# Reordering the kernel tail: the last expert's activation transposes and the interleaving of the gate products with the x2 transposes

A Trainium2 kernel in raw Bass, reviewed for correctness before it was run.

## The reference

~~~python
import jax, jax.numpy as jnp
from jax import lax
import numpy as np
D_MODEL = 1024
BATCH = 1
SEQ = 512
DEPTH = 1
DEC_BATCH = 8
DEC_SEQ = 4
PAST_LEN = 4096
PAGE_SIZE = 128
MIX_WIDTH = D_MODEL
POOL_WIDTH = MIX_WIDTH // 2
POOL_WINDOWS = (2, 4, 8, 16)
POOL_GROUPS = len(POOL_WINDOWS)
POOL_GROUP_DIM = POOL_WIDTH // POOL_GROUPS
POOL_BUF = max(POOL_WINDOWS) - 1
SGU_WIDTH = MIX_WIDTH - POOL_WIDTH
SGU_HEADS = 4
SGU_HEAD_DIM = SGU_WIDTH // SGU_HEADS
CHUNK = 128
IN_WIDTH = POOL_WIDTH + 2 * SGU_WIDTH
N_EXPERTS = 32
TOP_K = 4
D_FF = D_MODEL
SWIGLU_LIMIT = 7.0
SWIGLU_ALPHA = 1.702
MOE_BLOCK = 128
PLE_DIM = 256
RMS_EPS = 1e-6
LN_EPS = 1e-5
kernel_name = "hybrid_pool_sgu_moe_decoder_step"
def rmsnorm(x, g):
    xf = x.astype(jnp.float32)
    y = xf * lax.rsqrt(jnp.mean(xf * xf, axis=-1, keepdims=True) + RMS_EPS)
    return (y * g.astype(jnp.float32)).astype(x.dtype)
def head_layernorm(v, g, b):
    vf = v.astype(jnp.float32)
    mu = jnp.mean(vf, axis=-1, keepdims=True)
    var = jnp.mean(jnp.square(vf - mu), axis=-1, keepdims=True)
    y = (vf - mu) * lax.rsqrt(var + LN_EPS) * g.astype(jnp.float32) + b.astype(jnp.float32)
    return y.astype(v.dtype)
def pool_mix(z, prefix, pos0, w_pool, pool_scale):
    B, L, _ = z.shape
    ext = jnp.concatenate([prefix.astype(z.dtype), z], axis=1)
    cs = jnp.cumsum(ext.astype(jnp.float32), axis=1)
    cs = jnp.pad(cs, ((0, 0), (1, 0), (0, 0)))
    pos = pos0 + jnp.arange(L)
    outs = []
    for g, w in enumerate(POOL_WINDOWS):
        cols = slice(g * POOL_GROUP_DIM, (g + 1) * POOL_GROUP_DIM)
        hi = cs[:, POOL_BUF + 1:POOL_BUF + 1 + L, cols]
        lo = cs[:, POOL_BUF + 1 - w:POOL_BUF + 1 - w + L, cols]
        cnt = jnp.minimum(w, pos + 1).astype(jnp.float32)[None, :, None]
        outs.append((hi - lo) / cnt)
    pooled = jnp.stack(outs, axis=2)
    diff = pooled - z.astype(jnp.float32).reshape(B, L, POOL_GROUPS, POOL_GROUP_DIM)
    y = jnp.einsum('blgc,gcd->blgd', diff.astype(z.dtype), w_pool) * pool_scale
    return y.reshape(B, L, POOL_WIDTH), ext[:, -POOL_BUF:]
def sgu_mix(v, w_s, b_s):
    B, L, H, dh = v.shape
    n_chunks = -(-L // CHUNK)
    pad = n_chunks * CHUNK - L
    vp = jnp.pad(v, ((0, 0), (0, pad), (0, 0), (0, 0))).reshape(B, n_chunks, CHUNK, H, dh)
    mask = jnp.tril(jnp.ones((CHUNK, CHUNK), dtype=bool))
    ws = jnp.where(mask[None], w_s, jnp.zeros_like(w_s))
    mixed = jnp.einsum('hij,bcjhd->bcihd', ws, vp) + b_s.T[None, None, :, :, None]
    return mixed.reshape(B, n_chunks * CHUNK, H, dh)[:, :L]
def mixer(h, pool_prefix, pos0, w_in, w_pool, pool_scale, sgu_ln_g, sgu_ln_b, sgu_w, sgu_b, w_out):
    B, L, _ = h.shape
    z = h @ w_in
    z_pool = z[..., :POOL_WIDTH]
    z_uv = jax.nn.gelu(z[..., POOL_WIDTH:], approximate=False)
    u = z_uv[..., :SGU_WIDTH].reshape(B, L, SGU_HEADS, SGU_HEAD_DIM)
    v = z_uv[..., SGU_WIDTH:].reshape(B, L, SGU_HEADS, SGU_HEAD_DIM)
    a_out, pool_buf = pool_mix(z_pool, pool_prefix, pos0, w_pool, pool_scale)
    v = head_layernorm(v, sgu_ln_g, sgu_ln_b)
    b_out = (u * sgu_mix(v, sgu_w, sgu_b)).reshape(B, L, SGU_WIDTH)
    mix = jnp.concatenate([a_out, b_out], axis=-1) @ w_out
    return mix, pool_buf, v.reshape(B, L, SGU_WIDTH)
def moe(h, w_router, b_router, w_up, b_up, w_down, b_down):
    B, L, D = h.shape
    T = B * L
    x = h.reshape(T, D)
    logits = (x @ w_router + b_router).astype(jnp.float32)
    top_logit, top_idx = lax.top_k(logits, TOP_K)
    top_w = jax.nn.softmax(top_logit, axis=-1).astype(x.dtype)
    A = T * TOP_K
    flat_e = top_idx.reshape(-1)
    flat_tok = jnp.arange(A) // TOP_K
    flat_w = top_w.reshape(-1)
    order = jnp.argsort(flat_e)
    sorted_e = flat_e[order]
    counts = jnp.bincount(flat_e, length=N_EXPERTS)
    padded = (counts + MOE_BLOCK - 1) // MOE_BLOCK * MOE_BLOCK
    pad_end = jnp.cumsum(padded)
    pad_start = pad_end - padded
    sort_start = jnp.cumsum(counts) - counts
    dest = pad_start[sorted_e] + (jnp.arange(A) - sort_start[sorted_e])
    n_blocks = -(-A // MOE_BLOCK) + N_EXPERTS
    n_slots = n_blocks * MOE_BLOCK
    slot_tok = jnp.full((n_slots,), T, dtype=jnp.int32).at[dest].set(flat_tok[order].astype(jnp.int32))
    slot_w = jnp.zeros((n_slots,), x.dtype).at[dest].set(flat_w[order])
    block_e = jnp.minimum(jnp.searchsorted(pad_end, jnp.arange(n_blocks) * MOE_BLOCK, side='right'),
                          N_EXPERTS - 1)
    x_pad = jnp.concatenate([x, jnp.zeros((1, D), x.dtype)], axis=0)
    xb = x_pad[slot_tok].reshape(n_blocks, MOE_BLOCK, D)
    def expert_block(args):
        xe, e = args
        gu = xe @ w_up[e] + b_up[e]
        glu = jnp.minimum(gu[:, :D_FF], SWIGLU_LIMIT)
        lin = jnp.clip(gu[:, D_FF:], -SWIGLU_LIMIT, SWIGLU_LIMIT)
        act = glu * jax.nn.sigmoid(SWIGLU_ALPHA * glu) * (lin + 1.0)
        return act @ w_down[e] + b_down[e]
    yb = lax.map(expert_block, (xb, block_e))
    y = jnp.zeros((T + 1, D), x.dtype).at[slot_tok].add(yb.reshape(n_slots, D) * slot_w[:, None])
    return y[:T].reshape(B, L, D)
def layer(x, p, pool_prefix, pos0, norm_mix, w_in, w_pool, pool_scale, sgu_ln_g, sgu_ln_b,
          sgu_w, sgu_b, w_out, norm_ffn, w_router, b_router, w_up, b_up, w_down, b_down,
          w_ple_gate, w_ple_proj):
    mix, pool_buf, v = mixer(rmsnorm(x, norm_mix), pool_prefix, pos0, w_in, w_pool, pool_scale,
                             sgu_ln_g, sgu_ln_b, sgu_w, sgu_b, w_out)
    x = x + mix
    x = x + moe(rmsnorm(x, norm_ffn), w_router, b_router, w_up, b_up, w_down, b_down)
    x = x + jax.nn.sigmoid(x @ w_ple_gate) * (p.astype(x.dtype) @ w_ple_proj)
    return x, pool_buf, v
def setup_inputs(seed: int = 0) -> dict:
    key = jax.random.key(seed)
    ks = jax.random.split(key, 32)
    f32 = jnp.float32
    nrm = lambda k, shape, scale: jax.random.normal(k, shape, f32) * scale
    return {
        "x_prompt": nrm(ks[0], (BATCH, SEQ, D_MODEL), 1.0),
        "x_sample": nrm(ks[1], (DEC_BATCH, DEC_SEQ, D_MODEL), 1.0),
        "state_pool": nrm(ks[2], (DEPTH, DEC_BATCH, POOL_BUF, POOL_WIDTH), 1.0),
        "p_prompt": nrm(ks[3], (DEPTH, BATCH, SEQ, PLE_DIM), 1.0),
        "p_sample": nrm(ks[4], (DEPTH, DEC_BATCH, DEC_SEQ, PLE_DIM), 1.0),
        "norm_mix": 1.0 + nrm(ks[5], (DEPTH, D_MODEL), 0.01),
        "w_in": nrm(ks[6], (DEPTH, D_MODEL, IN_WIDTH), D_MODEL ** -0.5),
        "w_pool": nrm(ks[7], (DEPTH, POOL_GROUPS, POOL_GROUP_DIM, POOL_GROUP_DIM), POOL_GROUP_DIM ** -0.5),
        "pool_scale": 1.0 + nrm(ks[8], (DEPTH, POOL_GROUPS, POOL_GROUP_DIM), 0.1),
        "sgu_ln_g": 1.0 + nrm(ks[9], (DEPTH, SGU_HEADS, SGU_HEAD_DIM), 0.01),
        "sgu_ln_b": nrm(ks[10], (DEPTH, SGU_HEADS, SGU_HEAD_DIM), 0.01),
        "sgu_w": nrm(ks[11], (DEPTH, SGU_HEADS, CHUNK, CHUNK), CHUNK ** -0.5),
        "sgu_b": 1.0 + nrm(ks[12], (DEPTH, SGU_HEADS, CHUNK), 0.1),
        "w_out": nrm(ks[13], (DEPTH, MIX_WIDTH, D_MODEL), MIX_WIDTH ** -0.5),
        "norm_ffn": 1.0 + nrm(ks[14], (DEPTH, D_MODEL), 0.01),
        "w_router": nrm(ks[15], (DEPTH, D_MODEL, N_EXPERTS), D_MODEL ** -0.5),
        "b_router": nrm(ks[16], (DEPTH, N_EXPERTS), 0.01),
        "w_up": nrm(ks[17], (DEPTH, N_EXPERTS, D_MODEL, 2 * D_FF), D_MODEL ** -0.5),
        "b_up": nrm(ks[18], (DEPTH, N_EXPERTS, 2 * D_FF), 0.01),
        "w_down": nrm(ks[19], (DEPTH, N_EXPERTS, D_FF, D_MODEL), D_FF ** -0.5),
        "b_down": nrm(ks[20], (DEPTH, N_EXPERTS, D_MODEL), 0.01),
        "w_ple_gate": nrm(ks[21], (DEPTH, D_MODEL, D_MODEL), D_MODEL ** -0.5),
        "w_ple_proj": nrm(ks[22], (DEPTH, PLE_DIM, D_MODEL), PLE_DIM ** -0.5),
        "norm_final": 1.0 + nrm(ks[23], (D_MODEL,), 0.01),
    }
def reference(x_prompt, x_sample, state_pool, p_prompt, p_sample, norm_mix, w_in, w_pool,
              pool_scale, sgu_ln_g, sgu_ln_b, sgu_w, sgu_b, w_out, norm_ffn, w_router, b_router,
              w_up, b_up, w_down, b_down, w_ple_gate, w_ple_proj, norm_final):
    xp, xs = x_prompt, x_sample
    zero_prefix = jnp.zeros((x_prompt.shape[0], POOL_BUF, POOL_WIDTH), x_prompt.dtype)
    pool_p, pool_s, v_s = [], [], []
    for i in range(DEPTH):
        lw = (norm_mix[i], w_in[i], w_pool[i], pool_scale[i], sgu_ln_g[i], sgu_ln_b[i], sgu_w[i],
              sgu_b[i], w_out[i], norm_ffn[i], w_router[i], b_router[i], w_up[i], b_up[i],
              w_down[i], b_down[i], w_ple_gate[i], w_ple_proj[i])
        xp, bp, _ = layer(xp, p_prompt[i], zero_prefix, 0, *lw)
        xs, bs, vs = layer(xs, p_sample[i], state_pool[i], PAST_LEN, *lw)
        pool_p.append(bp)
        pool_s.append(bs)
        v_s.append(vs)
    y_prompt = rmsnorm(xp, norm_final)
    y_sample = rmsnorm(xs, norm_final)
    new_pool_prompt = jnp.stack(pool_p, axis=0)
    new_pool_sample = jnp.stack(pool_s, axis=0)
    new_sgu_v_sample = jnp.stack(v_s, axis=0)
    return (y_prompt, y_sample, new_pool_prompt, new_pool_sample, new_sgu_v_sample)
_drawn_inputs = setup_inputs
def setup_inputs(seed=0):
    import zlib
    import numpy as np
    out = dict(_drawn_inputs(seed))
    spreads = {}
    factors = {'sgu_ln_g': 19.588,
     'sgu_ln_b': 65.024,
     'b_up': 8.0,
     'b_down': 59.875,
     'norm_final': 194.799,
     'norm_mix': 2.748,
     'norm_ffn': 10.959,
     'b_router': 8.0}
    for name, (base, spread) in spreads.items():
        noise = np.random.default_rng([zlib.crc32(name.encode()), seed]).standard_normal(out[name].shape)
        drawn = base * np.exp(spread * noise) if base else spread * noise
        out[name] = __import__('jax').numpy.asarray(drawn.astype(out[name].dtype))
    for name, factor in factors.items():
        out[name] = (out[name] * factor).astype(out[name].dtype)
    return out
~~~

## The kernel before

This version passed the check below.

Parts that the change does not touch are left out, as marked.

~~~python
from contextlib import ExitStack
import concourse.bass as bass
from concourse import mybir
F32 = mybir.dt.float32
F32R = mybir.dt.float32r
I32 = mybir.dt.int32
U32 = mybir.dt.uint32
ALU = mybir.AluOpType
ACT = mybir.ActivationFunctionType
AX = mybir.AxisListType
P = 128
RING = 6
SPLIT = 3
UP_CHUNKS = 8
DN_CHUNKS = 4
STEP_CHUNKS = UP_CHUNKS + DN_CHUNKS
POOL_LO = (4, 10)
FIRST_GATHER = 6
NO_ROW = 4096
def build(nc, x_prompt, x_sample, state_pool, p_prompt, p_sample, norm_mix, w_in, w_pool, pool_scale,
          sgu_ln_g, sgu_ln_b, sgu_w, sgu_b, w_out, norm_ffn, w_router, b_router, w_up, b_up, w_down,
          b_down, w_ple_gate, w_ple_proj, norm_final,
          y_prompt, y_sample, new_pool_prompt, new_pool_sample, new_sgu_v):
    SEQ, D = x_prompt.shape[1:]
    DB, DS = x_sample.shape[:2]
    NS = DB * DS
    T = SEQ + NS
    TT = SEQ // P + 1
    LAST = TT - 1
    NT = [P] * LAST + [NS]
    PW = state_pool.shape[3]
    PB = state_pool.shape[2]
    G = PW // P
    WINDOWS = (2, 4, 8, 16)
    KD = D // P
    IN = w_in.shape[2]
    SG = (IN - PW) // 2
    E = w_router.shape[2]
    FF = w_down.shape[2]
    TOPK = 4
    PD = w_ple_proj.shape[1]
    KP = PD // P
    OVER = T * TOPK // P - 1
    NBLK = E + OVER + 2
    LEAD = 16
    SB = LEAD + DS
    EXT = LEAD + SEQ + DB * SB
    NORM_EPS, LN_EPS = 1e-6, 1e-5
    LIMIT, ALPHA = 7.0, 1.702
    xn_dram = nc.dram_tensor("xn_rows", [T, D], F32, kind="Internal").ap()
    y4_dram = nc.dram_tensor("expert_rows", [T * TOPK, D], F32, kind="Internal").ap()
# ... lines 52 to 54 left out
    with ctx:
        def sb(name, shape, dt=F32, scope=ctx):
            return scope.enter_context(nc.sbuf_tensor(name, shape, dt))
        def sem(name):
            return ctx.enter_context(nc.semaphore(name))
# ... lines 60 to 215 left out
        HT = T // 2
        assert SEQ > HT
        STORES = 3 + DB
        YB = 2
        YK_SLOT = (4, 0)
        ps = ctx.enter_context(nc.psum_tensor("ps", [P, 8, 512], F32))
        START = [("xT", 0), ("v", 0), ("xT", 1), ("xT", 2), ("v", 1), ("xT", 3), ("xT", 4), ("v", 2), ("misc", 0), ("v", 3),
                 ("blockw", 0), ("v", 4)]
        assert TT == 5
        JOBS = [(name, "A" if name[0] in ("xT", "v") else "V") for name in START]
# ... lines 226 to 241 left out
        JOB = {name: n for n, (name, _) in enumerate(JOBS)}
        EMPTIED = {}
        for n, (name, who) in enumerate(JOBS):
            EMPTIED[name] = sum(w == who for _, w in JOBS[:n + 1])
        TOTAL = {who: sum(w == who for _, w in JOBS) for who in "AV"}
# ... lines 247 to 301 left out
        s_oh = sem("bias_picks_ready")
        s_glu = sem("glu_ready")
        s_lin = sem("lin_ready")
        s_sig = sem("sigmoid_ready")
        s_gs = sem("swish_ready")
        s_act = sem("activation_ready")
        s_atp = sem("activation_transposed")
        s_ahi = sem("aT_hi_ready")
        s_alo = sem("aT_lo_ready")
        s_y = sem("y_rows_ready")
        s_scat = sem("y_rows_stored")
        s_xzero = sem("x_rows_zeroed")
        s_xh = sem("xT_high_parts")
        s_xl = sem("xT_low_parts")
        s_wzh = sem("w_z_high_parts")
        s_wzl = sem("w_z_low_parts")
        s_wuh = sem("w_u_high_part")
        s_wul = sem("w_u_low_part")
        s_yk = [[sem(f"expert_rows_landed_{i}_{h}") for h in range(2)] for i in range(YB)]
        s_comb = sem("moe_added")
        s_x2tp = sem("x2_transposed")
        s_x2h = sem("x2T_hi_ready")
        s_x2l = sem("x2T_lo_ready")
        s_ghi = sem("gate_weights_hi")
        s_glo = sem("gate_weights_lo")
        s_gmm = sem("gate_done")
        s_gate = sem("gate_sigmoid")
        s_x3 = sem("x3_ready")
        s_sq3 = sem("squares3")
        s_var3 = sem("var3_ready")
        s_rstd3 = sem("rstd3_ready")
        s_orow = sem("out_rows_ready")
        s_ost = [sem("out_rows_stored_even"), sem("out_rows_stored_odd")]
        s_tchain = sem("tail_chain")
        gu = ps[:, 0:4, :].rearrange("p a b -> p (a b)")
        dn = ps[:, 4:6, :].rearrange("p a b -> p (a b)")
        tp = ps[:, 6:8, :].rearrange("p a b -> p (a b)")
        slot_sum = ps[:, 4, 0:1]
        LOS = {"V": [sum(c % STEP_CHUNKS not in POOL_LO for c in range(s)) for s in range(2 * STEP_CHUNKS + 1)],
               "P": [sum(c % STEP_CHUNKS in POOL_LO for c in range(s)) for s in range(2 * STEP_CHUNKS + 1)]}
        PER = {"V": STEP_CHUNKS - len(POOL_LO), "P": len(POOL_LO)}
        def lo_by(s):
            return "P" if s % STEP_CHUNKS in POOL_LO else "V"
        def wait_lo(eng, J, s):
            who = lo_by(s)
            eng.wait_ge(s_lo[who], PER[who] * J + LOS[who][s] + 1)
        def wait_hi(eng, J, s):
            eng.wait_ge(s_hi, STEP_CHUNKS * J + s + 1)
        def wait_split_used(eng, used, J, s):
            if not (isinstance(J, int) and STEP_CHUNKS * J + s < SPLIT):
                eng.wait_ge(used, STEP_CHUNKS * J + s - SPLIT + 1)
        def wait_landed(eng, J, s):
            eng.wait_ge(ring[s % RING], 32 * J + 16 * (s // RING) + 16)
        def tail_gate(act, t):
            act.wait_ge(s_gmm, t + 1)
            if t >= 2:
                act.wait_ge(s_x3, t - 1)
            act.activation(gate[:, t % 2, :], ps[:, 2 * (t % 2):2 * (t % 2) + 2, :].rearrange("p a n -> p (a n)"),
                           ACT.Sigmoid).then_inc(s_gate, 1)
            act.wait_ge(s_x3, t + 1)
            if t >= 1:
                act.wait_ge(s_sq3, t)
            act.activation(junk_t[:], resid[:, t, :], ACT.Square, accum_out=sq3[:, t:t + 1]).then_inc(s_sq3, 1)
        def gate_product(pe, t):
            pe.wait_ge(s_x2h, t + 1)
            pe.wait_ge(s_ghi, DN_CHUNKS)
            pe.wait_ge(s_glo, DN_CHUNKS)
            if t >= 2:
                pe.wait_ge(s_gate, t - 1)
            for b in range(2):
                cols = slice(b * 512, (b + 1) * 512)
                for k in range(KD):
                    pe.matmul(ps[:, 2 * (t % 2) + b, :], x2T_hi[:, t % 2, k, :], gate_hi[k // 2][:, k % 2, cols],
                              start=(k == 0), stop=False, skip_group_check=True)
                    pe.matmul(ps[:, 2 * (t % 2) + b, :], x2T_hi[:, t % 2, k, :], gate_lo[:, k, cols],
                              start=False, stop=False, skip_group_check=True)
            pe.wait_ge(s_x2l, t + 1)
            for b in range(2):
                for k in range(KD):
                    mm = pe.matmul(ps[:, 2 * (t % 2) + b, :], x2T_lo[:, t % 2, k, :],
                                   gate_hi[k // 2][:, k % 2, b * 512:(b + 1) * 512], start=False, stop=(k == KD - 1),
                                   skip_group_check=True)
            mm.then_inc(s_gmm, 1)
        block = ctx.enter_context(nc.Block())
        @block.sync
        def _(sp):
            def load(dst, src, name):
                sp.dma_start(dst, src).then_inc(ld[name], 16)
            w_in_v = w_in.rearrange("a (k p) n -> p (a k) n", p=P)
            def load_x(t):
                sp.dma_start(resid[:, t, :], x_prompt[0, t * P:(t + 1) * P, :]).then_inc(s_x[t], 16)
            load_x(0)
            load(w_v_sb[:, 0:KD // 2, :], w_in_v[:, 0:KD // 2, PW + SG:], "w_v")
            load_x(1)
            load(w_v_sb[:, KD // 2:, :], w_in_v[:, KD // 2:, PW + SG:], "w_v")
            load_x(2)
            load_x(3)
            sp.wait_ge(s_resid0, 1)
            sp.dma_start(resid[0:NS, LAST, :], x_sample.rearrange("b s d -> (b s) d")).then_inc(s_x[LAST], 16)
            load(sgu_w_sb[:], sgu_w[0].rearrange("h i j -> i h j"), "sgu")
            load(state_sb[0:DB * PB, :], state_pool[0].rearrange("b r c -> (b r) c"), "state")
            load(scale4[:], pool_scale[0], "state")
            load(ln_g[:], sgu_ln_g.rearrange("a h i -> (a h i)").partition_broadcast(P), "ln")
            load(ln_b[:], sgu_ln_b.rearrange("a h i -> (a h i)").partition_broadcast(P), "ln")
            for k in range(0, KD, 4):
                load(w_z_sb[:, k:k + 4, :], w_in_v[:, k:k + 4, 0:PW], "w_z")
            load(w_pool_sb[:], w_pool[0].rearrange("g c d -> c g d"), "pool_w")
            load(sgu_bias[:].rearrange("p h i -> p (h i)"), sgu_b.rearrange("a h i -> (a h i)").partition_broadcast(P), "small")
            load(gain2[:], norm_ffn[0].partition_broadcast(P), "gain2")
            load(w_router_sb[:], w_router[0].rearrange("(k p) e -> p k e", p=P), "router")
            load(b_router_sb[:], b_router, "router")
            for k in range(0, KD, 4):
                load(w_u_sb[:, k:k + 4, :], w_in_v[:, k:k + 4, PW:PW + SG], "w_u")
            sp.dma_start(new_pool_sample[0, :, 0:PB - DS, :], state_pool[0, :, DS:PB, :]).then_inc(s_out, 16)
            w_out_v = w_out.rearrange("a (i k p) n -> p (a i) k n", p=P, k=KD // 2)
            sp.wait_ge(s_job, JOB[("z", G - 1)] + 1)
            load(w_out_a[:], w_out_v[:, 0], "w_out")
            sp.wait_ge(s_job, JOB[("u", G - 1)] + 1)
            load(w_out_b[:, 0:KD // 4, :], w_out_v[:, 1, 0:KD // 4, :], "w_out2")
            load(w_out_b[:, KD // 4:, :], w_out_v[:, 1, KD // 4:, :], "w_out3")
            def raw_free(J, s):
                if isinstance(J, int):
                    sp.wait_ge(s_job, JOB[("u", G - 1) if s in (RING - 2, RING - 1) else ("out", LAST)] + 1)
                    if STEP_CHUNKS * J + s >= RING:
                        wait_hi(sp, J, s - RING)
                        wait_lo(sp, J, s - RING)
                    return
                who = lo_by(s - RING)
                hi = sp.to_reg(J * STEP_CHUNKS + (s - RING + 1))
                lo = sp.to_reg(J * PER[who] + (LOS[who][s - RING] + 1))
                sp.wait_ge(s_job, JOB[("out", LAST)] + 1)
                sp.wait_ge(s_hi, hi)
                sp.wait_ge(s_lo[who], lo)
            def load_up(J, s, e, c):
                raw_free(J, s)
                sp.dma_start(raw[:, s % RING, :], up_dram[bass.ds(e * UP_CHUNKS + c, 1), :, :].rearrange(
                    "a p n -> p (a n)")).then_inc(ring[s % RING], 16)
            def load_dn(J, s, e, c):
                raw_free(J, s)
                sp.dma_start(raw[:, s % RING, :].rearrange("p (j n) -> p j n", j=2),
# ... lines 442 to 475 left out
            J = n_over + (E - 1)
# ... lines 477 to 643 left out
        def _(act):
# ... lines 645 to 738 left out
            ple_out(1)
            def hi_part(J, s):
                wait_landed(act, J, s)
                wait_split_used(act, s_hused, J, s)
                if not (isinstance(J, int) and STEP_CHUNKS * J + s < SPLIT):
                    wait_lo(act, J, s - SPLIT)
                act.activation(w_hi[:, s % SPLIT, :], raw[:, s % RING, :], ACT.Copy).then_inc(s_hi, 1)
            for t in range(TT):
                act.wait_ge(s_xrow[t], 16)
            act.wait_ge(s_job, JOB[("logits", LAST)] + 1)
            hi_part(0, 0)
            hi_part(0, 1)
            for t in range(TT):
                act.wait_ge(s_top, t + 1)
                act.activation(exps[:, t, :], top8[:, t, 0:TOPK], ACT.Exp, bias=neg_max[:, t:t + 1],
                               accum_out=exp_sum[:, t:t + 1]).then_inc(s_exp, 1)
            ple_out(2)
            ple_out(3)
            def xT_high(u):
                act.wait_ge(s_xtp, u + 1)
                act.activation(xT_hi[:].rearrange("p k n -> p (k n)"), tp, ACT.Copy).then_inc(s_xhi, 1)
            def aT_high(u):
                act.wait_ge(s_atp, u + 1)
                act.activation(aT_hi[:].rearrange("p k n -> p (k n)"), tp, ACT.Copy).then_inc(s_ahi, 1)
            def sigmoid(u):
                act.wait_ge(s_glu, u + 1)
                act.activation(sig[:], glu[:], ACT.Sigmoid, scale=ALPHA).then_inc(s_sig, 1)
            def y_out(u, chunks):
                act.wait_ge(s_lused, chunks)
                if not (isinstance(u, int) and u == 0):
                    act.wait_ge(s_scat, 16 * u)
                act.activation(y_rows[:], dn, ACT.Copy).then_inc(s_y, 1)
            def step(J, first=False):
                for x in range(STEP_CHUNKS):
                    hi_part(J, UP_CHUNKS + x)
                    if x == 0 and first:
                        sigmoid(0)
                    if x == 2 and not first:
                        y_out(J - 1, STEP_CHUNKS * J + UP_CHUNKS)
                    if x == 4:
                        aT_high(J)
                    if x == 11:
                        sigmoid(J + 1)
                xT_high(J + 2)
            hi_part(0, 2)
            act.wait_ge(s_route, 1)
            xT_high(0)
            ple_out(LAST)
            for s in range(3, UP_CHUNKS):
                hi_part(0, s)
            act.wait_ge(s_lused, UP_CHUNKS)
            xT_high(1)
            step(0, first=True)
            step(1)
            with act.Fori(2, E - 1) as J:
                step(J)
            n_over = act.value_load(over_i[0:1, 0:1], min_val=0, max_val=OVER)
            with act.If(n_over > 0):
                with act.Fori(0, OVER) as b:
                    with act.If(b < n_over):
                        step(b + (E - 1))
            J = n_over + (E - 1)
            def gate_high(c):
                wait_landed(act, J, STEP_CHUNKS + c)
                act.activation(gate_hi[c][:].rearrange("p j n -> p (j n)"), raw[:, c, :], ACT.Copy).then_inc(s_ghi, 1)
            for x in range(3):
                hi_part(J, UP_CHUNKS + x)
            y_out(n_over + (E - 2), J * STEP_CHUNKS + UP_CHUNKS)
            aT_high(J)
            hi_part(J, UP_CHUNKS + 3)
            act.wait_ge(s_act, n_over + E)
            act.wait_ge(s_xlo, n_over + (E + 1))
            gate_high(0)
            gate_high(1)
            y_out(J, J * STEP_CHUNKS + STEP_CHUNKS)
            gate_high(2)
            gate_high(3)
            act.wait_ge(s_glo, DN_CHUNKS)
            for t in range(TT):
                act.wait_ge(s_x2tp, t + 1)
                if t >= 2:
                    act.wait_ge(s_gmm, t - 1)
                act.activation(x2T_hi[:, t % 2, :, :].rearrange("p k n -> p (k n)"), ps[:, 4 + 2 * (t % 2):6 + 2 * (t % 2), :].rearrange("p a n -> p (a n)"),
                               ACT.Copy).then_inc(s_x2h, 1)
                if t >= 1:
                    tail_gate(act, t - 1)
            tail_gate(act, LAST)
        @block.tensor
        def _(pe):
            pe.wait_ge(s_ident, 1)
            def transposes(name, src):
                job_free(pe, name)
                for k in range(KD):
                    mm = pe.transpose(bank(name, k // 4)[:, (k % 4) * P:(k % 4 + 1) * P], src[:, k * P:(k + 1) * P], ident[:])
                mm.then_inc(s_job, 1)
            def project_v(t):
                name = ("v", t)
                job_free(pe, name)
                pe.wait_ge(s_emptied["A"], EMPTIED[("xT", t)])
                pe.wait_ge(ld["w_v"], 32)
                for k in range(KD):
                    mm = pe.matmul(bank(name), xT[:, k, t * P:(t + 1) * P], w_v_sb[:, k, :], start=(k == 0), stop=(k == KD - 1))
                mm.then_inc(s_job, 1)
            def misc():
                name = ("misc", 0)
                job_free(pe, name)
                pe.wait_ge(s_wpart, 1)
                pe.wait_ge(ld["state"], 32)
                for h in range(G):
                    pe.transpose(bank(name)[:, h * P:(h + 1) * P], sgu_w_sb[:, h, :], ident[:])
                n = DB * PB
                for g in range(G):
                    pe.transpose(bank(name, 1)[:, g * n:(g + 1) * n], state_sb[0:n, g * P:(g + 1) * P], ident[0:n, 0:n])
                pe.transpose(bank(name, 1)[:, G * n:G * n + G], scale4[:], ident[0:G, 0:G]).then_inc(s_job, 1)
            def block_weights():
                name = ("blockw", 0)
                job_free(pe, name)
                pe.wait_ge(s_chain, 1)
                pe.wait_ge(s_emptied["V"], EMPTIED[("misc", 0)])
                for h in range(G):
                    mm = pe.matmul(bank(name)[0:NS, h * DS:(h + 1) * DS], rep[0:DS, :], wsT[0:DS, h, 0:DS], start=True, stop=True)
                mm.then_inc(s_job, 1)
            for what, t in START:
                if what == "xT":
                    pe.wait_ge(s_xn, t + 1)
                    transposes(("xT", t), xn[:, t % 2, :])
                elif what == "v":
                    project_v(t)
                elif what == "misc":
                    misc()
                else:
                    block_weights()
# ... lines 871 to 1009 left out
            def x_transposes(u):
# ... lines 1011 to 1017 left out
                mm.then_inc(s_xtp, 1)
            def a_transposes(u):
                pe.wait_ge(s_act, u + 1)
                pe.wait_ge(s_xlo, u + 2)
# ... lines 1022 to 1052 left out
                return gu, [(xT_hi[:, c, :], xT_lo[:, c, :], 0, 2 * FF)]
            def dn_args(c):
                return dn, [(aT_hi[:, 2 * c + j, :], aT_lo[:, 2 * c + j, :], j * D, D) for j in range(2)]
            def up_hi(J, s, c):
                hi_products(J, s, *up_args(c))
            def up_lo(J, s, c):
                lo_products(J, s, *up_args(c), c == UP_CHUNKS - 1)
            def dn_hi(J, s, c):
                hi_products(J, s, *dn_args(c))
            def dn_lo(J, s, c):
                lo_products(J, s, *dn_args(c), c == DN_CHUNKS - 1)
            def dn_start(u, found):
                pe.wait_ge(s_ahi, u + 1)
                pe.wait_ge(s_alo, u + 1)
                pe.wait_ge(s_oh, u + 2)
                pe.wait_ge(s_rows, found)
                if not (isinstance(u, int) and u == 0):
                    pe.wait_ge(s_y, u)
                bias(dn, oh_dn, 2 * FF, 2 * FF + D)
            def step(J, has_dn=True):
                up_start(J + 1)
                for c in range(UP_CHUNKS):
                    up_hi(J, UP_CHUNKS + c, c)
                    if c > 0:
                        up_lo(J, UP_CHUNKS + c - 1, c - 1)
                    elif has_dn:
                        dn_lo(J, UP_CHUNKS - 1, DN_CHUNKS - 1)
                    if c == 1:
                        a_transposes(J)
                    if c == 3:
                        slots(J + 2)
                for c in range(DN_CHUNKS):
                    if c == 0:
                        dn_start(J, J + 3)
                    dn_hi(J, 2 * UP_CHUNKS + c, c)
                    if c > 0:
                        dn_lo(J, 2 * UP_CHUNKS + c - 1, c - 1)
                    else:
                        up_lo(J, 2 * UP_CHUNKS - 1, UP_CHUNKS - 1)
                        x_transposes(J + 2)
            pe.wait_ge(s_bias, 2)
            x_transposes(0)
            embedding(LAST)
            pe.wait_ge(s_emptied["A"], TOTAL["A"])
            up_start(0)
            for c in range(UP_CHUNKS):
                up_hi(0, c, c)
                if c > 0:
                    up_lo(0, c - 1, c - 1)
                if c == 0:
                    slots(1)
            x_transposes(1)
            up_lo(0, UP_CHUNKS - 1, UP_CHUNKS - 1)
            step(0, has_dn=False)
            step(1)
            with pe.Fori(2, E - 1) as J:
                step(J)
            n_over = pe.value_load(over_i[0:1, 0:1], min_val=0, max_val=OVER)
            with pe.If(n_over > 0):
                with pe.Fori(0, OVER) as b:
                    with pe.If(b < n_over):
                        step(b + (E - 1))
            J = n_over + (E - 1)
            dn_lo(J, UP_CHUNKS - 1, DN_CHUNKS - 1)
            a_transposes(J)
            dn_start(J, J + 2)
            for c in range(DN_CHUNKS):
                dn_hi(J, UP_CHUNKS + c, c)
                if c > 0:
                    dn_lo(J, UP_CHUNKS + c - 1, c - 1)
            dn_lo(J, UP_CHUNKS + DN_CHUNKS - 1, DN_CHUNKS - 1)
            pe.wait_ge(s_y, n_over + E)
            for t in range(TT):
                pe.wait_ge(s_comb, t + 1)
                if t >= 2:
                    pe.wait_ge(s_x2l, t - 1)
                for k in range(KD):
                    mm = pe.transpose(ps[:, 4 + 2 * (t % 2) + k // 4, (k % 4) * P:(k % 4 + 1) * P],
                                      resid[:, t, k * P:(k + 1) * P], ident[:])
                mm.then_inc(s_x2tp, 1)
                if t >= 1:
                    gate_product(pe, t - 1)
            gate_product(pe, LAST)
        @block.vector
        def _(dve):
            chain = [0]
            def link(ins):
                chain[0] += 1
                ins.then_inc(s_chain, 1)
                dve.wait_ge(s_chain, chain[0])
            dve.wait_ge(s_ident, 1)
            link(dve.tensor_copy(rep[0:DS, :].rearrange("p (b s) -> p b s", b=DB),
                                 ident[0:DS, 0:DS].rearrange("p (o s) -> p o s", o=1).to_broadcast([DS, DB, DS])))
            dve.wait_ge(ld["gain"], 16)
            for t in range(TT):
                dve.wait_ge(s_sq, t + 1)
                dve.tensor_scalar(var1[:, t:t + 1], sq1[:, t:t + 1], 1.0 / D, NORM_EPS, ALU.mult, ALU.add).then_inc(s_var, 1)
                dve.wait_ge(s_rstd, t + 1)
                if t >= 2:
                    job_filled(dve, ("xT", t - 2))
                dve.scalar_tensor_tensor(out=xn[:, t % 2, :], in0=resid[:, t, :], scalar=rstd1[:, t:t + 1], in1=gain[:],
                                         op0=ALU.mult, op1=ALU.mult).then_inc(s_xn, 1)
            def layernorm_stats(t):
                n = NT[t]
                dve.wait_ge(s_emptied["A"], EMPTIED[("v", t)])
                for h in range(G):
                    ins = dve.bn_stats(stats[0:n, h, :], v_sb[0:n, t, h * P:(h + 1) * P])
                link(ins)
                for h in range(G):
                    ins = dve.bn_aggr(mean_var[0:n, t, h, :], stats[0:n, h, :])
                link(ins)
                dve.tensor_scalar(ln_var[0:n, t, :], mean_var[0:n, t, :, 1], LN_EPS, None, ALU.add).then_inc(s_lnv, 1)
            def difference(g):
                w = 1.0 / WINDOWS[g]
                dve.wait_ge(s_sum, g + 1)
                if g >= 1:
                    job_filled(dve, ("pool", g - 1))
                link(dve.tensor_tensor(sumA[:, LEAD:2 * LEAD], sumA[:, LEAD:2 * LEAD], head_fix[:, g, :], ALU.mult))
                dve.scalar_tensor_tensor(out=diff[:, 0:SEQ], in0=sumA[:, LEAD:LEAD + SEQ], scalar=w,
                                         in1=ext[:, g, LEAD:LEAD + SEQ], op0=ALU.mult, op1=ALU.subtract)
                def new(a):
                    return a.rearrange("p (b s) -> p b s", b=DB)[:, :, LEAD:]
                dve.scalar_tensor_tensor(out=diff[:, SEQ:T].rearrange("p (b s) -> p b s", b=DB),
                                         in0=new(sumA[:, LEAD + SEQ:]), scalar=w, in1=new(ext[:, g, LEAD + SEQ:]),
                                         op0=ALU.mult, op1=ALU.subtract).then_inc(s_diff, 1)
            def pool_out(g):
                name = ("pool", g)
                job_filled(dve, name)
                dve.tensor_scalar(ext[:, g, LEAD:LEAD + SEQ], bank(name), scaleT[:, g:g + 1], None, ALU.mult).then_inc(s_mix, 1)
                dve.tensor_scalar(ext[:, g, LEAD + SEQ:LEAD + T], bank(name, 1)[:, 0:NS], scaleT[:, g:g + 1], None,
                                  ALU.mult).then_inc(s_emptied["V"], 1)
            def layernorm_apply(t):
                n = NT[t]
                dve.wait_ge(s_lnr, t + 1)
                for h in range(G):
                    v = v_sb[0:n, t, h * P:(h + 1) * P]
                    ins = dve.tensor_scalar(v, v, mean_var[0:n, t, h, 0:1], ln_rstd[0:n, t, h:h + 1], ALU.subtract, ALU.mult)
                link(ins)
                v = v_sb[0:n, t, :]
                link(dve.tensor_tensor(v, v, ln_g[0:n, :], ALU.mult))
                dve.tensor_tensor(v, v, ln_b[0:n, :], ALU.add).then_inc(s_v, 1)
            def gating_out(g):
                name = ("gating", g)
                job_filled(dve, name)
                if g >= 1:
                    dve.wait_ge(s_mix, 2 * g)
# ... lines 1199 to 1346 left out
            LINKS = 5 + 2 + 1
# ... lines 1348 to 1375 left out
            def xT_low(u):
                dve.wait_ge(s_xhi, u + 1)
                dve.tensor_tensor(xT_lo[:].rearrange("p k n -> p (k n)"), tp, xT_hi[:].rearrange("p k n -> p (k n)").bitcast(F32),
                                  ALU.subtract).then_inc(s_xlo, 1)
            def aT_low(u):
                dve.wait_ge(s_ahi, u + 1)
                dve.tensor_tensor(aT_lo[:].rearrange("p k n -> p (k n)"), tp, aT_hi[:].rearrange("p k n -> p (k n)").bitcast(F32),
# ... lines 1383 to 1392 left out
            def step(J, first=False):
                moe["n"] = 0
                for x in range(STEP_CHUNKS):
                    s = UP_CHUNKS + x
                    if x == 1 and first:
                        activation(0)
                    if x == 2:
                        find(J + 2)
                        next_expert(J + 2)
                    if lo_by(s) == "V":
                        lo_part(J, s)
                    if x == 4:
                        aT_low(J)
                    if x == 6:
                        row_numbers(J + 2)
                    if x == 10:
                        clamps(J + 1, STEP_CHUNKS * J + 2 * UP_CHUNKS)
                activation(J + 1)
                bias_picks(J + 2)
                xT_low(J + 2)
                assert moe["n"] == LINKS
            moe["base"] = chain[0]
            dve.tensor_copy(block_expert[:, 0:E], expert_iota[:])
            mlink(dve.tensor_tensor(over_cmp[:], over_end[:].rearrange("p (o e) -> p o e", o=1).to_broadcast([P, OVER + 2, E]),
                                   block_iota[:, 0:OVER + 2].rearrange("p (b o) -> p b o", o=1).to_broadcast([P, OVER + 2, E]),
                                   ALU.is_le))
            mlink(dve.tensor_reduce(block_expert[:, E:], over_cmp[:], AX.X, ALU.add))
            dve.tensor_copy(block_expert_i[:], block_expert[:]).then_inc(s_route, 1)
            dve.wait_ge(s_route, 1)
            mlink(dve.memset(oh_up[:].bitcast(F32), 0.0))
            next_expert(0)
            dve.wait_ge(s_exp, TT)
            mlink(dve.reciprocal(exp_rcp[:], exp_sum[:]))
            dve.tensor_tensor(topw[:], exps[:], exp_rcp[:].rearrange("p (t o) -> p t o", o=1).to_broadcast([P, TT, TOPK]), ALU.mult)
            bias_picks(0)
            lo_part(0, 0)
            xT_low(0)
            lo_part(0, 1)
            dve.wait_ge(s_emptied["A"], TOTAL["A"])
            lo_part(0, 2)
            find(1)
            next_expert(1)
            for s in range(3, UP_CHUNKS):
                if lo_by(s) == "V":
                    lo_part(0, s)
                if s == 3:
                    row_numbers(1)
            clamps(0, UP_CHUNKS)
            bias_picks(1)
            xT_low(1)
            before_steps = moe["base"] + moe["n"]
            moe["base"] = before_steps
            step(0, first=True)
            moe["base"] = before_steps + LINKS
            step(1)
            with dve.Fori(2, E - 1) as J:
                moe["base"] = J * LINKS + before_steps
                step(J)
            n_over = dve.value_load(over_i[0:1, 0:1], min_val=0, max_val=OVER)
            with dve.If(n_over > 0):
                with dve.Fori(0, OVER) as b:
                    with dve.If(b < n_over):
                        moe["base"] = (b + (E - 1)) * LINKS + before_steps
                        step(b + (E - 1))
            J = n_over + (E - 1)
            for x in range(3):
                if lo_by(UP_CHUNKS + x) == "V":
                    lo_part(J, UP_CHUNKS + x)
            aT_low(J)
            if lo_by(UP_CHUNKS + 3) == "V":
                lo_part(J, UP_CHUNKS + 3)
            dve.wait_ge(s_lused, n_over * STEP_CHUNKS + E * STEP_CHUNKS)
            for c in range(DN_CHUNKS):
                dve.wait_ge(s_ghi, c + 1)
                dve.tensor_tensor(gate_lo[:, 2 * c:2 * c + 2, :].rearrange("p j n -> p (j n)"), raw[:, c, :],
                                  gate_hi[c][:].rearrange("p j n -> p (j n)").bitcast(F32), ALU.subtract).then_inc(s_glo, 1)
            dve.wait_ge(ld["gain_f"], 16)
            tail = [0]
            def tlink(ins):
                tail[0] += 1
                ins.then_inc(s_tchain, 1)
                dve.wait_ge(s_tchain, tail[0])
            def combine(t):
                n = NT[t]
                x = resid[0:n, t, :]
                i = YK_SLOT[t % YB]
                yk = raw[0:n, i:i + 2, :].rearrange("p a (b d) -> p (a b) d", d=D)
                for k in range(TOPK):
                    if k % 2 == 0:
                        dve.wait_ge(s_yk[t % YB][k // 2], 16 * (t // YB + 1))
                    ins = dve.scalar_tensor_tensor(out=x, in0=yk[:, k, :], scalar=topw[0:n, t, k:k + 1], in1=x,
                                                   op0=ALU.mult, op1=ALU.add)
                    if k < TOPK - 1:
                        tlink(ins)
                ins.then_inc(s_comb, 1)
            def finish(t):
                dve.wait_ge(s_gate, t + 1)
                dve.wait_ge(s_x2tp, t + 1)
                n = NT[t]
                g = gate[0:n, t % 2, :]
                tlink(dve.tensor_tensor(g, g, ple[0:n, t, :], ALU.mult))
                dve.tensor_tensor(resid[0:n, t, :], resid[0:n, t, :], g, ALU.add).then_inc(s_x3, 1)
                dve.wait_ge(s_sq3, t + 1)
                dve.tensor_scalar(var3[:, t:t + 1], sq3[:, t:t + 1], 1.0 / D, NORM_EPS, ALU.mult, ALU.add).then_inc(s_var3, 1)
                dve.wait_ge(s_rstd3, t + 1)
                if t >= 2:
                    dve.wait_ge(s_ost[t % 2], 16 * (t // 2))
                dve.scalar_tensor_tensor(out=out_rows[:, t % 2, :], in0=resid[:, t, :], scalar=rstd3[:, t:t + 1], in1=gain_f[:],
                                         op0=ALU.mult, op1=ALU.mult).then_inc(s_orow, 1)
            def x2_low(t):
                dve.wait_ge(s_x2h, t + 1)
                dve.tensor_tensor(x2T_lo[:, t % 2].rearrange("p k n -> p (k n)"),
                                  ps[:, 4 + 2 * (t % 2):6 + 2 * (t % 2), :].rearrange("p a n -> p (a n)"),
                                  x2T_hi[:, t % 2].rearrange("p k n -> p (k n)").bitcast(F32), ALU.subtract).then_inc(s_x2l, 1)
            for t in range(TT):
                combine(t)
                if t >= 1:
                    x2_low(t - 1)
                if t >= 2:
                    finish(t - 2)
            x2_low(LAST)
            finish(LAST - 1)
            finish(LAST)
_INS = ["x_prompt", "x_sample", "state_pool", "p_prompt", "p_sample", "norm_mix", "w_in", "w_pool", "pool_scale",
        "sgu_ln_g", "sgu_ln_b", "sgu_w", "sgu_b", "w_out", "norm_ffn", "w_router", "b_router", "w_up", "b_up",
        "w_down", "b_down", "w_ple_gate", "w_ple_proj", "norm_final"]
_OUTS = [(1, 512, 1024), (8, 4, 1024), (1, 1, 15, 512), (1, 8, 15, 512), (1, 8, 4, 512)]
def kernel(**inputs):
    import numpy as _np
    import concourse.bacc as _bacc
    from concourse import mybir as _mybir
    from concourse.bass_utils import run_bass_kernel_spmd as _run
    nc = _bacc.Bacc("TRN2", target_bir_lowering=False, num_devices=1)
    arrays, args = {}, []
    for name in _INS:
        a = _np.ascontiguousarray(inputs[name])
        arrays[f"in_{name}_dram"] = a
        args.append(nc.dram_tensor(f"in_{name}_dram", a.shape, _mybir.dt.from_np(a.dtype), kind="ExternalInput").ap())
    for i, shape in enumerate(_OUTS):
        args.append(nc.dram_tensor(f"out_{i}_dram", shape, _mybir.dt.from_np(_np.dtype("float32")), kind="ExternalOutput").ap())
# ... lines 1533 to 1536 left out
~~~

## The change

The change shortens the serial tail after the last expert step. The tensor engine transposes the last activation before it finishes the previous expert's final down chunk. The scalar and vector engines then split that transpose earlier, ahead of the remaining weight splits. In the gate stage, each tile's products are divided into high and low parts, and the next tile's x2 transposes are issued between them so that the tensor engine has work while the low part is formed.

~~~diff
--- before.py
+++ after.py
@@ -361,9 +361,9 @@
             act.wait_ge(s_x3, t + 1)
             if t >= 1:
                 act.wait_ge(s_sq3, t)
             act.activation(junk_t[:], resid[:, t, :], ACT.Square, accum_out=sq3[:, t:t + 1]).then_inc(s_sq3, 1)
-        def gate_product(pe, t):
+        def gate_hi_products(pe, t):
             pe.wait_ge(s_x2h, t + 1)
             pe.wait_ge(s_ghi, DN_CHUNKS)
             pe.wait_ge(s_glo, DN_CHUNKS)
             if t >= 2:
@@ -374,8 +374,9 @@
                     pe.matmul(ps[:, 2 * (t % 2) + b, :], x2T_hi[:, t % 2, k, :], gate_hi[k // 2][:, k % 2, cols],
                               start=(k == 0), stop=False, skip_group_check=True)
                     pe.matmul(ps[:, 2 * (t % 2) + b, :], x2T_hi[:, t % 2, k, :], gate_lo[:, k, cols],
                               start=False, stop=False, skip_group_check=True)
+        def gate_low_products(pe, t):
             pe.wait_ge(s_x2l, t + 1)
             for b in range(2):
                 for k in range(KD):
                     mm = pe.matmul(ps[:, 2 * (t % 2) + b, :], x2T_lo[:, t % 2, k, :],
@@ -800,12 +801,13 @@
             J = n_over + (E - 1)
             def gate_high(c):
                 wait_landed(act, J, STEP_CHUNKS + c)
                 act.activation(gate_hi[c][:].rearrange("p j n -> p (j n)"), raw[:, c, :], ACT.Copy).then_inc(s_ghi, 1)
-            for x in range(3):
-                hi_part(J, UP_CHUNKS + x)
+            hi_part(J, UP_CHUNKS)
+            hi_part(J, UP_CHUNKS + 1)
+            aT_high(J)
             y_out(n_over + (E - 2), J * STEP_CHUNKS + UP_CHUNKS)
-            aT_high(J)
+            hi_part(J, UP_CHUNKS + 2)
             hi_part(J, UP_CHUNKS + 3)
             act.wait_ge(s_act, n_over + E)
             act.wait_ge(s_xlo, n_over + (E + 1))
             gate_high(0)
@@ -1112,28 +1114,31 @@
                 with pe.Fori(0, OVER) as b:
                     with pe.If(b < n_over):
                         step(b + (E - 1))
             J = n_over + (E - 1)
+            a_transposes(J)
             dn_lo(J, UP_CHUNKS - 1, DN_CHUNKS - 1)
-            a_transposes(J)
             dn_start(J, J + 2)
             for c in range(DN_CHUNKS):
                 dn_hi(J, UP_CHUNKS + c, c)
                 if c > 0:
                     dn_lo(J, UP_CHUNKS + c - 1, c - 1)
             dn_lo(J, UP_CHUNKS + DN_CHUNKS - 1, DN_CHUNKS - 1)
             pe.wait_ge(s_y, n_over + E)
-            for t in range(TT):
+            def x2_transposes(t):
                 pe.wait_ge(s_comb, t + 1)
                 if t >= 2:
                     pe.wait_ge(s_x2l, t - 1)
                 for k in range(KD):
                     mm = pe.transpose(ps[:, 4 + 2 * (t % 2) + k // 4, (k % 4) * P:(k % 4 + 1) * P],
                                       resid[:, t, k * P:(k + 1) * P], ident[:])
                 mm.then_inc(s_x2tp, 1)
-                if t >= 1:
-                    gate_product(pe, t - 1)
-            gate_product(pe, LAST)
+            x2_transposes(0)
+            for t in range(TT):
+                gate_hi_products(pe, t)
+                if t < LAST:
+                    x2_transposes(t + 1)
+                gate_low_products(pe, t)
         @block.vector
         def _(dve):
             chain = [0]
             def link(ins):
@@ -1457,9 +1462,10 @@
             J = n_over + (E - 1)
             for x in range(3):
                 if lo_by(UP_CHUNKS + x) == "V":
                     lo_part(J, UP_CHUNKS + x)
-            aT_low(J)
+                if x == 0:
+                    aT_low(J)
             if lo_by(UP_CHUNKS + 3) == "V":
                 lo_part(J, UP_CHUNKS + 3)
             dve.wait_ge(s_lused, n_over * STEP_CHUNKS + E * STEP_CHUNKS)
             for c in range(DN_CHUNKS):
~~~

## The check

The check is the build for the chip, then a run in the instruction-level simulator with its race detector on. The run must end, and the outputs must be finite and agree with the reference within bounds. The ways it can end:

A. it passes
B. a data race: two accesses to the same memory (SBUF, PSUM or DRAM) that nothing orders, a PSUM bank conflict among them
C. a semaphore race: a wait that different increments can meet, or an increment or clear that is not ordered with a wait and can change what the wait sees
D. deadlock or hang: instructions wait on each other for ever, whether the build finds the cycle, the simulator stops, or the run times out
E. NaN or inf turns up in an output or on the way
F. wrong values: finite, but they differ from the reference by more than the check allows
G. a read of memory that was never written or still holds another tile's data, or an access out of bounds
H. the build refuses the kernel: no space, an operand or instruction that the hardware rules do not allow, or a check of the builder such as low-precision accumulation
I. the chip stops the program with an error

## The review, before the run

Let J = n_over + E - 1 and number the weight chunks 12J + s.

**Least trusted place: `aT_hi` at the start of the tail.**

`aT_hi` is a single buffer, and `dn_args(c)` gives the down products `aT_hi[:, 2 * c + j, :]` and `aT_lo[...]`. The leftover `dn_lo(J, UP_CHUNKS - 1, DN_CHUNKS - 1)` is chunk 12J+7, the last low product of expert J-1. The body of `lo_products` is not shown. A low-weight product must multiply the high part of the activation, so it should read `aT_hi[:, 6:8, :]` of expert J-1.

The writer is ACT's `aT_high(J)`, which overwrites all of `aT_hi` behind one wait, `act.wait_ge(s_atp, u + 1)`.

- **Before:** PE ran `dn_lo` and then `a_transposes(J)`, so `s_atp` reaching J+1 implied that `dn_lo` had finished. ACT also ran `y_out(J-1)`, which waits `s_lused >= 12J+8`, ahead of `aT_high(J)`. Two separate edges protected the buffer.
- **After:** PE runs `a_transposes(J)`, which raises `s_atp`, and only then `dn_lo`. ACT runs `aT_high(J)` before `y_out`. Both edges are gone.

The remaining ACT waits do not restore the order:
- `hi_part(J, 8)` and `hi_part(J, 9)` need `s_hused` up to 12J+7, which counts high products only.
- They also need the low splits of chunks 12J+5 and 12J+6. Those splits need `s_lused` of at most 12J+4.
- Nothing ACT has waited on reaches `s_lused` 12J+8.

PE's read of `aT_hi` in `dn_lo` and ACT's write in `aT_high(J)` are therefore unordered. In time, both start when the transposes finish. The steady `step` keeps `dn_lo` at c == 0 and `a_transposes` at c == 1, which is a safe order for this buffer.

**Other places checked**

- `aT_lo`: its previous readers should be the high products, the last being chunk 12J+7 in the preceding step. They precede `a_transposes` on PE, so they are ordered through `s_atp`, `s_ahi`. Safe.
- `tp` (banks 6 and 7): `a_transposes` still waits `s_xlo >= J+2`, so both readers of the preceding x transposes are done. Safe.
- `dn` (banks 4 and 5): `y_out(J-1)` waits `s_lused`, and `dn_start` waits `s_y >= J`. Safe.
- Deadlock at the tail start: `s_act >= J+1` and `s_xlo >= J+2` come from the preceding DVE step. Its `clamps` waits only for 12(J-1)+16 low products, so it does not need the postponed `dn_lo`. `hi_part(J, 10)` now follows `y_out(J-1)`, which needs an earlier scatter and chunk 12J+7. `dn_hi` for that chunk comes later on PE. No cycle is visible.
- DVE: `aT_low(J)` after `lo_part(J, 8)` needs `aT_high`, which needs `s_atp >= J+1` and, ahead of it on ACT, `hi_part(J, 9)`. No cycle.
- Gate PSUM: `gate_hi_products(t)` writes banks 2(t%2) and the next one, after `s_gate >= t-1`. The interposed `x2_transposes(t+1)` writes banks 6,7 or 4,5. The Trainium skill's page on PSUM limits a start flag's clearing to its own bank and quadrants, so the open gate sums survive.
- `x2T_hi` and `x2T_lo`: ACT waits `s_gmm >= t-1` before refilling, and `s_gmm` still rises after the low products. `x2_low(t)` follows through `s_x2h`. Safe.
- x2 banks: `s_x2l >= t-1` covers both readers of tile t-2. The first use is covered by `s_y >= n_over + E` for banks 4,5 and by `s_ahi`, `s_alo` for banks 6,7.
- Gate trips 0 to 4: `s_x2tp`, `s_x2h`, `s_x2l`, `s_gmm` and `s_gate` each rise once per tile. `finish(t-2)` runs after `x2_low(t-1)` and meets `tail_gate(t-2)`. No cycle.
- Shapes, dtypes and semaphore totals are unchanged. No memory is newly allocated.

If the detector missed the race, the last low-weight correction of expert J-1 would use the wrong activation, a finite error.

Chances: A 6%, B 86%, C 2%, D 3%, E 0.5%, F 1.5%, G 0.5%, H 0.4%, I 0.1%.

Forecast: B

## The result

The version failed with a data race.

~~~text
RaceCondition: Single-core race (core 0)
WRITE(aT_hi) without proper synchronization with prior op READ(aT_hi) which is PE instruction #6151, but this WRITE is only synchronized with PE instructions through #6149.
Prior Instruction I-3725 :  PE Matmult out=[dt.float32@ps_set+2560:[[4096, 128], [1, 512]]] in=[dt.float32r@w_lo_set+2560:[[6144, 128], [1, 512]], dt.float32r@aT_hi_set+768:[[1024, 128], [1, 128]]] start_tensor_calc=False stop_tensor_calc=False tile_size=(128, 128) tile_position=(0, 0) 
Current Instruction I-1609 : ACT Activation wait:S[activation_transposed]>=R[Activation_tmp_1606] out=[dt.float32r@aT_hi_set:[[1024, 128], [1, 1024]]] in=[dt.float32@ps_set+3072:[[4096, 128], [1, 1024]], 0, 1, 0] func=ActivationFunctionType.Copy  update:S[aT_hi_ready]++1
~~~

## The repair

A later version passed the same check. Against the failing version:

~~~diff
--- before.py
+++ after.py
@@ -798,18 +798,19 @@
                 with act.Fori(0, OVER) as b:
                     with act.If(b < n_over):
                         step(b + (E - 1))
             J = n_over + (E - 1)
             def gate_high(c):
                 wait_landed(act, J, STEP_CHUNKS + c)
                 act.activation(gate_hi[c][:].rearrange("p j n -> p (j n)"), raw[:, c, :], ACT.Copy).then_inc(s_ghi, 1)
             hi_part(J, UP_CHUNKS)
             hi_part(J, UP_CHUNKS + 1)
+            act.wait_ge(s_lused, J * STEP_CHUNKS + UP_CHUNKS)
             aT_high(J)
             y_out(n_over + (E - 2), J * STEP_CHUNKS + UP_CHUNKS)
             hi_part(J, UP_CHUNKS + 2)
             hi_part(J, UP_CHUNKS + 3)
             act.wait_ge(s_act, n_over + E)
             act.wait_ge(s_xlo, n_over + (E + 1))
             gate_high(0)
             gate_high(1)
             y_out(J, J * STEP_CHUNKS + STEP_CHUNKS)
~~~

## Why

**The fault.** `aT_hi` has one buffer, and at the start of the tail it still holds expert J-1's activation. One reader is left: the leftover `dn_lo(J, UP_CHUNKS - 1, DN_CHUNKS - 1)`. By `dn_args`, its last chunk takes `aT_hi[:, 2 * c + j, :]` with c = 3, so slices 6 and 7.

The change removed both orders that held ACT's overwrite behind that read.

- On PE, `a_transposes(J)` now comes before `dn_lo`. ACT's wait in `aT_high`, `act.wait_ge(s_atp, u + 1)`, therefore proves only that PE got as far as the transposes.
- On ACT, `aT_high(J)` now comes before `y_out(n_over + (E - 2), J * STEP_CHUNKS + UP_CHUNKS)`. That call's `act.wait_ge(s_lused, chunks)` with 12J+8 had stood in front of the overwrite.

The waits that ACT still makes first do not help. `hi_part` for s = 8 and s = 9 waits for `s_hused` at 12J+6 and 12J+7, and for the low splits of s = 5 and s = 6. None of these shows that the low product of chunk 12J+7 has finished.

**The message.** Its operands identify that product:

- `aT_hi_set+768` is slice 768 / 128 = 6, that is c = 3, j = 0.
- `w_lo_set+2560` has row length 6144 = 3 * 2048. The offset is slot 1, column 512. Slot 1 fits s = 7, since 7 % 3 = 1; the tail's other c = 3 product has s = 11 and uses slot 2.
- `ps_set+2560` is bank 5, the second half of `dn`.

The current instruction is an ACT Copy from `ps_set+3072`, which is bank 6 (`tp`). It writes 1024 columns of `aT_hi` and waits on `activation_transposed`. It is covered through PE #6149, and the read is #6151, a later PE instruction. This is what follows from a signal raised by the transposes with `dn_lo` behind it.

The steady `step` has the same slot pattern. It keeps the safe order, with `dn_lo` at c == 0 and `a_transposes` at c == 1, and it is untouched by the change.

**The repair.** Its one added line, `act.wait_ge(s_lused, J * STEP_CHUNKS + UP_CHUNKS)`, stands before `aT_high(J)`. It asks for 12J+8 finished low products, which includes chunk 12J+7. The overwrite then follows the read by a real semaphore edge, so this cures the race and does not merely quiet the check. The identical wait inside `y_out` that follows is now already met.

It adds no cycle. On PE, `dn_lo` comes before `dn_start`, the first tail code shown that waits for `s_ahi`, so the awaited count does not depend on the waiting write. The passing run agrees. The kernel already used the same form earlier: PE issues `x_transposes(1)` before the last `up_lo`, and ACT does `act.wait_ge(s_lused, UP_CHUNKS)` before `xT_high(1)`.

The split of the gate products, the interleaved `x2_transposes`, the DVE move of `aT_low(J)` and PE's new order all remain in the version that passed. None of them needed changing once the wait was there.

**Other cures, not run.** Restoring either PE's old order or ACT's old order alone should also cure this race, since each gave an edge before.

**Not settled.** Part of the body of `a_transposes` and the whole body of `lo_products` are left out, so #6149 and #6150 cannot be tied to particular lines. The time gained by the change, and how much the added wait gives back, are not shown.

## On a chip

It could do harm on a chip. The Trainium skill's overview page says engines run in parallel and that unsynchronised access to the same memory is a real hazard, so ACT could replace slices 6 and 7 of `aT_hi` before PE has read them, and the low-weight correction of expert J-1's last down chunk would use expert J's activation. Whether the timing would let that happen, and how large the finite error would be, nothing shown settles.

## The review in hindsight

The forecast was right, and the named place is the one in the tool's message. The deciding step was to ask what `s_atp` still proves once `a_transposes(J)` precedes `dn_lo` on PE, and then to look for a second edge on ACT. The review found that `y_out`'s wait for `s_lused >= 12J+8` had been that edge and now came too late. It then counted the remaining `hi_part` waits and showed that none reaches the low product of chunk 12J+7.

It had to infer that the low product reads `aT_hi`, because the body of `lo_products` is left out, and it said so. The operand `aT_hi_set+768` confirms the inference: it is slice 6, the first of the range `aT_hi[:, 6:8, :]` that the review gave. The places it called safe, the gate reordering and the DVE move among them, are unchanged in the version that passed.

## What to carry to other kernels

When a producer's signal is moved earlier in one engine's order, list what that signal used to prove besides the data it announces; here it also proved that the buffer's last reader had finished. When a change reorders two engines at once, check each single-buffered tile for the edge that orders its next write after its last read, because either order may have been the only one left. If no such edge is left, wait explicitly on the reader's own completion count before the overwrite, and check that the new wait closes no cycle.
